# A change to a kernel

A Trainium2 kernel in Tile. Each change is traced through the code before it is run; then its result is given, and at the end why.

## The inputs

From the reference program:

~~~python
D_MODEL = 1024
BATCH = 1
SEQ = 1024
DEPTH = 1
GLA_HEADS = 4
GLA_DK = 64
GLA_DV = 128
GLA_RANK = 16
GLA_GATE_TEMP = 16.0
GLA_CHUNK = 64
GLA_WIDTH = GLA_HEADS * GLA_DV
DIFF_HEADS = 4
DIFF_DH = 64
DIFF_DV = 2 * DIFF_DH
DIFF_WIDTH = DIFF_HEADS * DIFF_DV
Q_BLOCK = 128
MIX_WIDTH = GLA_WIDTH + DIFF_WIDTH
REL_BUCKETS = 32
REL_MAX_DIST = 128
D_FF = 2816
CONV_WIDTH = 3
N_MOD = 6
EPS = 1e-6
IN_SIZES = (
    GLA_HEADS * GLA_DK,
    GLA_HEADS * GLA_DK,
    GLA_WIDTH,
    GLA_WIDTH,
    GLA_RANK,
    GLA_RANK,
    DIFF_HEADS * 2 * DIFF_DH,
    DIFF_HEADS * 2 * DIFF_DH,
    DIFF_WIDTH,
)
IN_TOTAL = sum(IN_SIZES)
kernel_name = "hymba_gla_diffattn_convffn_encoder"
_first_inputs = setup_inputs
_narrow_inputs = setup_inputs
~~~

The reference program's inputs, by name, type and shape:

~~~text
x: float32 [1, 1024, 1024]
c: float32 [1, 1024]
positions: int32 [1, 1024]
w_ada: float32 [1, 1024, 6144]
b_ada: float32 [1, 6144]
attn_norm_w: float32 [1, 1024]
w_in: float32 [1, 1024, 3104]
gla_dec_w_fwd: float32 [1, 16, 256]
gla_dec_b_fwd: float32 [1, 256]
gla_dec_w_bwd: float32 [1, 16, 256]
gla_dec_b_bwd: float32 [1, 256]
gla_norm_w: float32 [1, 512]
diff_lambda_q1: float32 [1, 64]
diff_lambda_k1: float32 [1, 64]
diff_lambda_q2: float32 [1, 64]
diff_lambda_k2: float32 [1, 64]
diff_norm_w: float32 [1, 128]
rel_bias_table: float32 [32, 4]
w_out: float32 [1, 1024, 1024]
ffn_norm_w: float32 [1, 1024]
w_up: float32 [1, 1024, 5632]
conv_w: float32 [1, 3, 5632]
conv_b: float32 [1, 5632]
w_down: float32 [1, 2816, 1024]
final_norm_w: float32 [1024]
~~~

## The kernel

This version passes the check below. Parts that the changes do not touch are left out, as marked.

~~~python
from contextlib import ExitStack
import concourse.bass as bass
import concourse.tile as tile
from concourse import mybir
from concourse.masks import make_identity
from concourse._compat import with_exitstack
F32 = mybir.dt.float32
F32R = mybir.dt.float32r
I32 = mybir.dt.int32
AF = mybir.ActivationFunctionType
ALU = mybir.AluOpType
AX = mybir.AxisListType
PSUM = bass.MemoryType.PSUM
P = 128
L = 1024
D = 1024
KT = D // P
NTT = L // P
TH = 512
GH = 4
DK = 64
DV = 128
RANK = 16
CH = 64
NCH = L // CH
DH_HEADS = 4
BUCKETS = 32
DFF = 2816
NFT = DFF // P
EPS = 1e-6
LAM_INIT = 0.2
INV_SQRT = 0.125
TEMP = 16.0
OFF_QG, OFF_KG, OFF_VG, OFF_RG = 0, 256, 512, 1024
OFF_LRF = 1536
OFF_QD, OFF_KD, OFF_VD = 1568, 2080, 2592
NREL = 2 * L - 1
PITCH = 2 * L
FAST_HEAD = P * (PITCH + 1) + PITCH
GEN0 = DH_HEADS * FAST_HEAD
GEN_BLK = P * PITCH
SK_SIZE = GEN0 + DH_HEADS * NTT * GEN_BLK
STARTS = [-(1 << 24), -90, -63, -45, -31, -22, -15, -11, -7, -6, -5, -4, -3, -2, -1, 0,
          1, 2, 3, 4, 5, 6, 7, 8, 12, 16, 23, 32, 46, 64, 91]
BUCKET_AT = [15, 14, 13, 12, 11, 10, 9, 8, 7, 6, 5, 4, 3, 2, 1, 0,
             17, 18, 19, 20, 21, 22, 23, 24, 25, 26, 27, 28, 29, 30, 31]
def run_all(gen):
    for _ in gen:
        pass
class Filler:
    def __init__(self, gens):
        self.gens = list(gens)
    def step(self, n=1):
        while n > 0 and self.gens:
            try:
                next(self.gens[0])
                n -= 1
            except StopIteration:
                self.gens.pop(0)
    def drain(self):
        while self.gens:
            self.step()
@with_exitstack
def hymba_kernel(ctx, tc, ins, bounds, out):
    nc = tc.nc
    V, S, G, T = nc.vector, nc.scalar, nc.gpsimd, nc.tensor
# ... lines 67 to 72 left out
    cp = ctx.enter_context(tc.tile_pool(name="cp", bufs=1))
    sp = ctx.enter_context(tc.tile_pool(name="sp", bufs=2))
    pp = ctx.enter_context(tc.tile_pool(name="pp", bufs=1, space=PSUM))
    heap = {}
    def open_heap(key, name, n, side, reuse="tile"):
        cm = tc.tile_pool(name=name, bufs=1, side=side, reuse_waits=reuse)
        heap[key] = (cm.__enter__(), n, cm)
    def close_heap(key):
        heap.pop(key)[2].__exit__(None, None, None)
    sk_t = tc.dram_tile([SK_SIZE], F32, name="sk")
    o_d = tc.dram_tile([2, 2, 2 * GH, P, TH], F32, name="o_d")
    lr_d = tc.dram_tile([64, L], F32, name="lr_d")
    gqk_d = tc.dram_tile([2, 2, P, L], F32, name="gqk_d")
    g2_d = tc.dram_tile([GH, 2, P, L], F32, name="g2_d")
    v_d = tc.dram_tile([GH, P, NTT, P], F32, name="v_d")
    r_d = tc.dram_tile([GH, P, L], F32, name="r_d")
    qk_d = tc.dram_tile([DH_HEADS, 2, 2, P, L], F32, name="qk_d")
    N_A, N_B, NRAW, NW = 20, 16, 2, 6
    open_heap("a", "heap_a", N_A, "left")
    open_heap("b", "heap_b", N_B, "right")
    def big(name, dt=F32, shape=None, key="a"):
        pool, n, _ = heap[key]
        return pool.tile(shape or [P, L], dt, name=name, tag="big_" + key, bufs=n)
    def half(name, dt=F32, shape=None, tag="half"):
        return sp.tile(shape or [P, TH], dt, name=name, tag=tag, bufs=5 if tag == "half" else 4)
    def raw_tile(name, shape=None):
        return sp.tile(shape or [P, 4, 256], F32, name=f"raw_{name}", tag="raw", bufs=NRAW)
    def w_tile(name, which, shape):
        return sp.tile(shape, F32R, name=f"w{which}_{name}", tag=f"w{which}", bufs=NW)
    def mm_ps(name, shape=None, tag="mm"):
        return pp.tile(shape or [P, TH], F32, name=name, tag=tag, bufs=2 if tag == "mm" else 1)
    def s_ps(name):
        return pp.tile([P, L], F32, name=name, tag="S", bufs=2)
    def small(name, n=1, bufs=4):
        return sp.tile([P, n], F32, name=name, tag=name.rstrip("0123456789_"), bufs=bufs)
    tsl = lambda i: slice(i * TH, (i + 1) * TH)
    psl = lambda i: slice(i * P, (i + 1) * P)
    F, B = slice(0, DK), slice(DK, P)
    ident = cp.tile([P, P], F32, name="ident")
    make_identity(nc, ident)
    ones = cp.tile([P, P], F32, name="ones")
    G.memset(ones, 1.0)
    inv_dv = cp.tile([P, P], F32, name="inv_dv")
    G.memset(inv_dv, 1.0 / DV)
    eps_c = cp.tile([P, 1], F32, name="eps_c")
    G.memset(eps_c, EPS)
    one_c = cp.tile([P, 1], F32, name="one_c")
    G.memset(one_c, 1.0)
    NPOS = 93
    pos_a = cp.tile([NPOS, 11], I32, name="pos_a")
    pos_b = cp.tile([NPOS, 11], I32, name="pos_b")
# ... lines 124 to 126 left out
    rows1 = cp.tile([81, P], F32, name="rows1")
    vec = lambda ap: ap.rearrange("(n p) -> n p", p=P)
    S.dma_start(out=rows1[0:8], in_=vec(ins["c"][0]))
    S.dma_start(out=rows1[8:16], in_=vec(ins["attn_norm_w"][0]))
    S.dma_start(out=rows1[16:24], in_=vec(ins["ffn_norm_w"][0]))
    S.dma_start(out=rows1[24:72], in_=vec(ins["b_ada"][0]))
    xt = [None] * NTT
    def load_x(t):
        xt[t] = big(f"x{t}")
        nc.sync.dma_start(out=xt[t], in_=x[psl(t), :])
    def load_ada(part, jj, tile_of):
        t = []
        for q in range(2):
            w = tile_of(f"wada{part}_{jj}_{q}")
            nc.sync.dma_start(
                out=w,
                in_=w_ada[tsl(q), part * D + jj * 256: part * D + (jj + 1) * 256]
                .rearrange("(k p) n -> p k n", p=P))
            t.append(w)
        return t
# ... lines 147 to 152 left out
    S.dma_start(out=rows1[72:76], in_=vec(ins["gla_norm_w"][0]))
    S.dma_start(out=rows1[76:77], in_=vec(ins["diff_norm_w"][0]))
    S.dma_start(out=rows1[77:81, 0:DK], in_=ins["gla_dec_b_fwd"][0].rearrange("(h d) -> h d", d=DK))
    S.dma_start(out=rows1[77:81, DK:P], in_=ins["gla_dec_b_bwd"][0].rearrange("(h d) -> h d", d=DK))
    hi_lo = []
    for nm, src in (("a", pos_a), ("b", pos_b)):
        part_i = cp.tile([NPOS, 11], I32, name=f"part_i{nm}")
        hi_f = cp.tile([NPOS, 11], F32, name=f"hi_f{nm}")
        lo_f = cp.tile([NPOS, 11], F32, name=f"lo_f{nm}")
        V.tensor_scalar(out=part_i, in0=src, scalar1=16, scalar2=None, op0=ALU.arith_shift_right)
        V.tensor_copy(out=hi_f, in_=part_i)
        V.tensor_scalar(out=part_i, in0=src, scalar1=65535, scalar2=None, op0=ALU.bitwise_and)
        V.tensor_copy(out=lo_f, in_=part_i)
        hi_lo.append((hi_f, lo_f))
    dpos = cp.tile([NPOS, 11], F32, name="dpos")
    dlo = cp.tile([NPOS, 11], F32, name="dlo")
    V.tensor_tensor(out=dpos, in0=hi_lo[1][0], in1=hi_lo[0][0], op=ALU.subtract)
    V.tensor_tensor(out=dlo, in0=hi_lo[1][1], in1=hi_lo[0][1], op=ALU.subtract)
    V.scalar_tensor_tensor(out=dpos, in0=dpos, scalar=65536.0, in1=dlo, op0=ALU.mult, op1=ALU.add)
    V.tensor_scalar(out=dlo, in0=dpos, scalar1=1.0, scalar2=None, op0=ALU.not_equal)
    nmis = cp.tile([NPOS, 1], F32, name="nmis")
    V.tensor_reduce(out=nmis, in_=dlo, axis=AX.X, op=ALU.max)
    mis_ps = mm_ps("mis_ps")
    T.matmul(mis_ps[0:1, 0:1], nmis, ones[0:NPOS, 0:1], start=True, stop=True)
    flag_f = cp.tile([1, 1], F32, name="flag_f")
    V.tensor_scalar(out=flag_f, in0=mis_ps[0:1, 0:1], scalar1=0.5, scalar2=None, op0=ALU.is_gt)
    flag_i = cp.tile([1, 1], I32, name="flag_i")
    V.tensor_copy(out=flag_i, in_=flag_f)
# ... lines 181 to 186 left out
    cols = cp.tile([P, 81], F32, name="cols")
    cps = mm_ps("cols_ps")
    T.transpose(cps[:, 0:81], rows1, ident[0:81, 0:81])
    V.tensor_copy(out=cols, in_=cps[:, 0:81])
    attn_w, ffn_w, b_ada = cols[:, 8:16], cols[:, 16:24], cols[:, 24:72]
    gla_w, diff_w, dec_b = cols[:, 72:76], cols[:, 76:77], cols[:, 77:81]
    silc = cp.tile([P, 8], F32, name="silc")
    S.activation(silc, cols[:, 0:8], AF.Exp, scale=-1.0)
    V.tensor_scalar(out=silc, in0=silc, scalar1=1.0, scalar2=None, op0=ALU.add)
    V.reciprocal(out=silc, in_=silc)
    V.tensor_tensor(out=silc, in0=silc, in1=cols[:, 0:8], op=ALU.mult)
    modc = cp.tile([P, 48], F32, name="modc")
    a_at = cp.tile([P, KT], F32, name="a_at")
    a_ff = cp.tile([P, KT], F32, name="a_ff")
    sh_at, sh_ff = modc[:, 0:8], modc[:, 24:32]
    def ada_cols(part, jj, tiles, on_pe):
        ps = mm_ps(f"ada_ps{part}_{jj}", tag="at" if on_pe or part == 0 else "mm")
        if on_pe:
            for b in range(2):
                for k in range(KT):
                    T.matmul(ps[:, b:b + 1], tiles[k // 4][:, k % 4, psl(b)], silc[:, k:k + 1],
                             start=(k == 0), stop=(k == KT - 1))
        else:
            acc = sp.tile([P, 256], F32, name=f"acc{part}_{jj}", tag="acc", bufs=2)
            for k in range(KT):
                w = tiles[k // 4][:, k % 4, :]
                if k == 0:
                    V.tensor_scalar(out=acc, in0=w, scalar1=silc[:, 0:1], scalar2=None, op0=ALU.mult)
                else:
                    V.scalar_tensor_tensor(out=acc, in0=w, scalar=silc[:, k:k + 1], in1=acc,
                                           op0=ALU.mult, op1=ALU.add)
            for b in range(2):
                T.matmul(ps[:, b:b + 1], acc[:, psl(b)], ones[:, 0:1], start=True, stop=True)
        c0 = part * 8 + 2 * jj
        V.tensor_tensor(out=modc[:, c0:c0 + 2], in0=ps[:, 0:2], in1=b_ada[:, c0:c0 + 2], op=ALU.add)
    def gen_ada(parts):
        for part in parts:
            for jj in range(4):
                ada_cols(part, jj, load_ada(part, jj, raw_tile), False)
                yield
    def gate_row(part, name):
        row = big(name)
        for j in range(KT):
            ps = mm_ps(f"{name}_ps{j}")
            c = part * 8 + j
            T.matmul(ps[:, 0:P], modc[:, c:c + 1].to_broadcast([P, P]), ident, start=True, stop=True)
            S.copy(out=row[:, psl(j)], in_=ps[:, 0:P])
        return row
    def rstd_of(src, name):
        junk = big(f"junk_{name}")
        ss = small(f"ss_{name}")
        S.activation(junk, src, AF.Square, accum_out=ss)
        lv = small(f"lv_{name}")
        S.activation(lv, ss, AF.Ln, scale=1.0 / D, bias=eps_c)
        rs = small(f"rs_{name}")
        S.activation(rs, lv, AF.Exp, scale=-0.5)
        return rs, junk
    def split(dst_hi, dst_lo, src, lo_eng):
        S.copy(out=dst_hi, in_=src)
        lo_eng.tensor_tensor(out=dst_lo, in0=src, in1=dst_hi.bitcast(F32), op=ALU.subtract)
    def xn_tile(src, name):
        rs, junk = rstd_of(src, name)
        V.tensor_scalar(out=junk, in0=src, scalar1=rs, scalar2=None, op0=ALU.mult)
        return junk
    def mod_T(xn4, j, th, a_col, sh_col, hi, lo, name, lo_eng, tag):
        ps = mm_ps(f"{name}_ps{j}_{th}", tag=tag)
        for i in range(4):
            T.transpose(ps[:, psl(i)], xn4[i][:, psl(j)], ident)
        hf = half(f"{name}_hf{j}_{th}")
        V.tensor_scalar(out=hf, in0=ps, scalar1=a_col[:, j:j + 1], scalar2=sh_col[:, j:j + 1],
                        op0=ALU.mult, op1=ALU.add)
        split(hi, lo, hf, lo_eng)
    def w_chunks(pieces, name, row=None):
        raw = raw_tile(name)
        for off, ap in pieces:
            nc.sync.dma_start(out=raw[:, :, off:off + ap.shape[2]], in_=ap)
        n = max(off + ap.shape[2] for off, ap in pieces)
        res = []
        for c in range(2):
            hi = w_tile(f"{name}_{c}", "hi", [P, 2, 256])
            lo = w_tile(f"{name}_{c}", "lo", [P, 2, 256])
            split(hi[:, :, 0:n], lo[:, :, 0:n], raw[:, 2 * c:2 * c + 2, 0:n], G)
            res.append((hi, lo))
        return res
    def w_rows(ap, row, name, mul_eng):
        raw = raw_tile(name, [P, 2, TH])
        nc.sync.dma_start(out=raw, in_=ap)
        res = []
        for i in range(2):
            hi = w_tile(f"{name}_{i}", "hi", [P, TH])
            lo = w_tile(f"{name}_{i}", "lo", [P, TH])
            mul_eng.tensor_tensor(out=raw[:, i, :], in0=raw[:, i, :], in1=row, op=ALU.mult)
            split(hi, lo, raw[:, i, :], G)
            res.append((hi, lo))
        return res
    def w_in_half(ranges, q, name):
        return w_chunks([(o, w_in[tsl(q), c0:c0 + n].rearrange("(k p) n -> p k n", p=P))
                         for o, c0, n in ranges], f"{name}_{q}")
    def w_in_unit(ranges, name):
        return w_in_half(ranges, 0, name) + w_in_half(ranges, 1, name)
    def wk(chunks, k):
        hi, lo = chunks[k // 2]
        return hi[:, k % 2, :], lo[:, k % 2, :]
    h_hi, h_lo = [None] * KT, [None] * KT
    def mm3(ps, wh, wl, rh, rl, first, last):
        T.matmul(ps, wh, rh, start=first, stop=False)
        T.matmul(ps, wh, rl, start=False, stop=False)
        T.matmul(ps, wl, rh, start=False, stop=last)
    def proj_T(chunks, m, th, name):
        ps = mm_ps(name)
        for k in range(KT):
            hi, lo = wk(chunks, k)
            mm3(ps, hi[:, psl(m)], lo[:, psl(m)], h_hi[k][:, tsl(th)], h_lo[k][:, tsl(th)],
                k == 0, k == KT - 1)
        return ps
    def proj_nat(chunks, tt, name):
        ps = mm_ps(name, [P, TH])
        for k in range(KT):
            hi, lo = wk(chunks, k)
            mm3(ps[:, 0:256], h_hi[k][:, psl(tt)], h_lo[k][:, psl(tt)], hi, lo, k == 0, k == KT - 1)
        return ps
    GQK = lambda pr: [(0, OFF_QG + pr * P, P), (P, OFF_KG + pr * P, P)]
    xn = [xn_tile(xt[t], f"xa{t}") for t in range(4)]
    for t in range(4, NTT):
        load_x(t)
    wl = big("wlr", F32R, [P, KT, 64])
    raw_lr = raw_tile("lr", [P, KT, 32])
    nc.sync.dma_start(out=raw_lr, in_=w_in[:, OFF_LRF:OFF_LRF + 32].rearrange("(k p) n -> p k n", p=P))
    split(wl[:, :, 0:32], wl[:, :, 32:64], raw_lr, V)
    g0 = []
    g0_ps = [s_ps(f"gqk0_ps{m}") for m in range(2)]
    lr_ps = [mm_ps(f"lr_ps{th}") for th in range(2)]
    for jj in range(4):
        if jj > 0:
            ada_tiles[(1, jj)] = load_ada(1, jj, ada_tile)
            ada_tiles[(0, jj)] = load_ada(0, jj, ada_tile)
        if jj % 2 == 0:
            g0 += w_in_half(GQK(0), jj // 2, "gqk0")
        ada_cols(1, jj, ada_tiles[(1, jj)], True)
        ada_cols(0, jj, ada_tiles[(0, jj)], False)
        js = slice(2 * jj, 2 * jj + 2)
        V.scalar_tensor_tensor(out=a_at[:, js], in0=modc[:, 8 + 2 * jj:10 + 2 * jj], scalar=1.0,
                               in1=attn_w[:, js], op0=ALU.add, op1=ALU.mult)
        if jj == 0:
            xn += [xn_tile(xt[t], f"xa{t}") for t in range(4, NTT)]
        for j in (2 * jj, 2 * jj + 1):
            h_hi[j], h_lo[j] = big(f"h_hi{j}", F32R, key="b"), big(f"h_lo{j}", F32R, key="b")
            for th in range(2):
                mod_T(xn[4 * th:4 * th + 4], j, th, a_at, sh_at, h_hi[j][:, tsl(th)], h_lo[j][:, tsl(th)], "h", G, "at" if th else "o")
            hi, lo = wk(g0, j)
            for th in range(2):
                for m in range(2):
                    mm3(g0_ps[m][:, tsl(th)], hi[:, psl(m)], lo[:, psl(m)], h_hi[j][:, tsl(th)],
                        h_lo[j][:, tsl(th)], j == 0, j == KT - 1)
                T.matmul(lr_ps[th][0:64], wl[:, j, :], h_hi[j][:, tsl(th)], start=(j == 0), stop=False)
                T.matmul(lr_ps[th][0:64], wl[:, j, :], h_lo[j][:, tsl(th)], start=False, stop=(j == KT - 1))
    def evac_gqk(ps, pr, which, th):
        o = half(f"gqk{pr}_{which}_{th}")
        S.activation(o, ps, AF.Copy, scale=INV_SQRT if which == 0 else 1.0)
        nc.sync.dma_start(out=gqk_d[which, pr, :, tsl(th)], in_=o)
    for th in range(2):
        o = half(f"lr{th}")
        S.copy(out=o[0:64], in_=lr_ps[th][0:64])
        nc.sync.dma_start(out=lr_d[:, tsl(th)], in_=o[0:64])
    for m in range(2):
        for th in range(2):
            evac_gqk(g0_ps[m][:, tsl(th)], 0, m, th)
    def bias_tables():
        tabr = cp.tile([2 * BUCKETS, DH_HEADS], F32, name="tabr")
        S.dma_start(out=tabr[0:BUCKETS], in_=tab_in)
        S.dma_start(out=tabr[BUCKETS:2 * BUCKETS], in_=tab_in)
        bnd = cp.tile([2 * BUCKETS, 2], F32, name="bnd")
        S.dma_start(out=bnd, in_=bounds)
        tabs = half("tabs", F32R, [P, DH_HEADS, P])[0:2 * BUCKETS]
        V.tensor_scalar(out=tabr, in0=tabr, scalar1=-1.0, scalar2=None, op0=ALU.mult)
        S.copy(out=tabs, in_=tabr.unsqueeze(2).to_broadcast([2 * BUCKETS, DH_HEADS, P]))
        lo_sl = slice(BUCKETS, 2 * BUCKETS)
        V.tensor_tensor(out=tabs[lo_sl],
                        in0=tabr[lo_sl].unsqueeze(2).to_broadcast([BUCKETS, DH_HEADS, P]),
                        in1=tabs[lo_sl].bitcast(F32), op=ALU.subtract)
        oh = []
        for c in range(2):
            io = big(f"io{c}", I32)
            G.iota(io[0:64], pattern=[[1, L]], base=c * L - (L - 1), channel_multiplier=0)
            fo = big(f"fo{c}")
            V.tensor_copy(out=fo[0:64], in_=io[0:64])
            ge = big(f"ge{c}")
            V.tensor_scalar(out=ge[0:64], in0=fo[0:64], scalar1=bnd[:, 0:1], scalar2=None, op0=ALU.is_ge)
            o = big(f"oh{c}", F32R)
            V.scalar_tensor_tensor(out=o[0:64], in0=fo[0:64], scalar=bnd[:, 1:2], in1=ge[0:64],
                                   op0=ALU.is_lt, op1=ALU.mult)
            oh.append(o)
        for h in range(DH_HEADS):
            for c in range(2):
                tb = big(f"tb{h}_{c}")
                ps = s_ps(f"tb_ps{h}_{c}")
                for n in range(2):
                    T.matmul(ps[:, tsl(n)], tabs[:, h, :], oh[c][0:64, tsl(n)], start=True, stop=True)
                S.copy(out=tb, in_=ps)
                w = L if c == 0 else L - 1
                base = h * FAST_HEAD + c * L
                dst = sk_t[base:base + P * (PITCH + 1)].rearrange("(p r) -> p r", r=PITCH + 1)[:, 0:w]
                nc.sync.dma_start(out=dst, in_=tb[:, 0:w])
    def load_bias(h, qb):
        t = big(f"bias{h}_{qb}")
        f_off = h * FAST_HEAD + (L - 1) - P * qb
        g_off = GEN0 + (h * NTT + qb) * GEN_BLK
        off = nc.s_assert_within(f_off + gen * (g_off - f_off), 0, SK_SIZE - GEN_BLK,
                                 skip_runtime_bounds_check_because="both offsets are constants of the shapes")
        src = sk_t[bass.ds(off, GEN_BLK)].rearrange("(p r) -> p r", r=PITCH)[:, 0:L]
        nc.sync.dma_start(out=t, in_=src)
        return t
    lam_r = cp.tile([1, 4, DK], F32, name="lam_r")
    for i, nm in enumerate(("diff_lambda_q1", "diff_lambda_k1", "diff_lambda_q2", "diff_lambda_k2")):
        S.dma_start(out=lam_r[:, i, :], in_=ins[nm])
    lam_p = cp.tile([1, 2, DK], F32, name="lam_p")
    V.tensor_tensor(out=lam_p, in0=lam_r[:, 0::2, :], in1=lam_r[:, 1::2, :], op=ALU.mult)
    lam_s = cp.tile([1, 2], F32, name="lam_s")
    V.tensor_reduce(out=lam_s, in_=lam_p, axis=AX.X, op=ALU.add)
    S.activation(lam_s, lam_s, AF.Exp)
    lam_v = cp.tile([1, 1], F32, name="lam_v")
    V.scalar_tensor_tensor(out=lam_v, in0=lam_s[:, 0:1], scalar=LAM_INIT, in1=lam_s[:, 1:2],
                           op0=ALU.add, op1=ALU.subtract)
    lam_ps = mm_ps("lam_ps")
    T.matmul(lam_ps[:, 0:1], ones[0:1, :], lam_v, start=True, stop=True)
    nlam = cp.tile([P, 1], F32, name="nlam")
    V.tensor_scalar(out=nlam, in0=lam_ps[:, 0:1], scalar1=-1.0, scalar2=None, op0=ALU.mult)
    dw08 = cp.tile([P, 1], F32, name="dw08")
    V.tensor_scalar(out=dw08, in0=diff_w, scalar1=1.0 - LAM_INIT, scalar2=None, op0=ALU.mult)
    vd = {}
    qk = {}
    def gen_vd(pr):
        ch = w_in_unit([(0, OFF_VD + pr * 256, 256)], f"vd{pr}")
        yield
        tiles = []
        for g in range(2):
            hi = big(f"vd_hi{pr}_{g}", F32R, [P, 4, 256])
            lo = big(f"vd_lo{pr}_{g}", F32R, [P, 4, 256])
            tiles.append((hi, lo))
        vd[pr] = tiles
        for tt in range(NTT):
            ps = proj_nat(ch, tt, f"vd_ps{pr}_{tt}")
            hi, lo = tiles[tt // 4]
            S.copy(out=hi[:, tt % 4, :], in_=ps[:, 0:256])
            V.tensor_tensor(out=lo[:, tt % 4, :], in0=ps[:, 0:256], in1=hi[:, tt % 4, :].bitcast(F32),
                            op=ALU.subtract)
            if tt % 2 == 1:
                yield
    def gen_qk(h):
        ch = w_in_unit([(0, OFF_QD + h * P, P), (P, OFF_KD + h * P, P)], f"qk{h}")
        yield
        for which in range(2):
            for th in range(2):
                ps = proj_T(ch, which, th, f"qk_ps{h}_{which}_{th}")
                hi = half(f"qk_hi{h}_{which}_{th}", F32R)
                lo = half(f"qk_lo{h}_{which}_{th}", F32R)
                if which == 0:
                    S.activation(hi, ps, AF.Copy, scale=-INV_SQRT)
                    V.scalar_tensor_tensor(out=lo, in0=ps, scalar=-INV_SQRT, in1=hi.bitcast(F32),
                                           op0=ALU.mult, op1=ALU.subtract)
                else:
                    S.copy(out=hi, in_=ps)
                    V.tensor_tensor(out=lo, in0=ps, in1=hi.bitcast(F32), op=ALU.subtract)
                nc.sync.dma_start(out=qk_d[h, which, 0, :, tsl(th)], in_=hi.bitcast(F32))
                nc.sync.dma_start(out=qk_d[h, which, 1, :, tsl(th)], in_=lo.bitcast(F32))
                yield
    def load_qk(h):
        qs = [big(f"qs{h}_{m}", F32R) for m in range(2)]
        k1 = [big(f"k1{h}_{m}", F32R) for m in range(2)]
        k2 = [big(f"k2{h}_{m}", F32R) for m in range(2)]
        for m in range(2):
            ms = slice(m * DK, (m + 1) * DK)
            for t, which, swap in ((qs[m], 0, 0), (k1[m], 1, 0), (k2[m], 1, 1)):
                for p in range(2):
                    nc.sync.dma_start(out=t[p * DK:(p + 1) * DK].bitcast(F32), in_=qk_d[h, which, p ^ swap, ms, :])
        qk[h] = (qs, k1, k2)
    def gen_gqk(pr):
        ch = w_in_unit(GQK(pr), f"gqk{pr}")
        yield
        for which in range(2):
            for th in range(2):
                evac_gqk(proj_T(ch, which, th, f"gqk_ps{pr}_{which}_{th}"), pr, which, th)
                yield
    def gen_gv(pr):
        ch = w_in_unit([(0, OFF_VG + pr * 256, 256)], f"gv{pr}")
        yield
        for t2 in range(NTT // 2):
            o = half(f"gv{pr}_{t2}", shape=[P, 2, 256])
            for i in range(2):
                ps = proj_nat(ch, 2 * t2 + i, f"gv_ps{pr}_{t2}_{i}")
                S.copy(out=o[:, i, :], in_=ps[:, 0:256])
            for i in range(2):
                nc.sync.dma_start(out=v_d[2 * pr + i, :, 2 * t2:2 * t2 + 2, :], in_=o[:, :, psl(i)])
            yield
    def gen_gr(pr):
        ch = w_in_unit([(0, OFF_RG + pr * 256, 256)], f"gr{pr}")
        yield
        for i in range(2):
            for th in range(2):
                ps = proj_T(ch, i, th, f"gr_ps{pr}_{i}_{th}")
                r = half(f"gr{pr}_{i}_{th}")
                S.activation(r, ps, AF.Exp, scale=-1.0)
                V.tensor_scalar(out=r, in0=r, scalar1=1.0, scalar2=None, op0=ALU.add)
                V.reciprocal(out=r, in_=r)
                V.tensor_tensor(out=r, in0=r, in1=ps, op=ALU.mult)
                nc.sync.dma_start(out=r_d[2 * pr + i, :, tsl(th)], in_=r)
                yield
    def head_norm(o_ps, w_col, k, th, r_t, name, htag, ptag):
        sq = half(f"sq_{name}", tag=htag)
        S.activation(sq, o_ps, AF.Square)
        ms = mm_ps(f"ms_{name}", tag=ptag)
        T.matmul(ms, inv_dv, sq, start=True, stop=True)
        rs = half(f"rsn_{name}", tag=htag)
        S.activation(rs, ms, AF.Ln, bias=eps_c)
        S.activation(rs, rs, AF.Exp, scale=-0.5)
        V.scalar_tensor_tensor(out=rs, in0=o_ps, scalar=w_col, in1=rs, op0=ALU.mult, op1=ALU.mult)
        if r_t is not None:
            G.tensor_tensor(out=rs, in0=rs, in1=r_t, op=ALU.mult)
        hi = half(f"ohi_{name}", F32R, tag=htag)
        lo = half(f"olo_{name}", F32R, tag=htag)
        split(hi, lo, rs, G)
        nc.sync.dma_start(out=o_d[th, 0, k], in_=hi.bitcast(F32))
        nc.sync.dma_start(out=o_d[th, 1, k], in_=lo.bitcast(F32))
# ... lines 510 to 512 left out
    def att_probs(h, qb):
        qs, k1, k2 = qk[h]
        bias = load_bias(h, qb)
        pr, zs = [], []
        for m in range(2):
            s = s_ps(f"s{h}_{qb}_{m}")
            for n in range(2):
                T.matmul(s[:, tsl(n)], qs[m][:, psl(qb)], k1[m][:, tsl(n)], start=True, stop=False)
                T.matmul(s[:, tsl(n)], qs[m][:, psl(qb)], k2[m][:, tsl(n)], start=False, stop=True)
            t = big(f"p{h}_{qb}_{m}")
            mx = small(f"mx_{h}_{qb}_{m}", bufs=6)
            V.tensor_tensor_reduce(out=t, in0=s, in1=bias, scale=1.0, scalar=3.0e38,
                                   op0=ALU.add, op1=ALU.min, accum_out=mx)
            z = small(f"z_{h}_{qb}_{m}", bufs=8)
            S.activation(t, t, AF.Exp, scale=-1.0, bias=mx, accum_out=z)
            pr.append(t)
            zs.append(z)
        pend_p[(h, qb)] = (pr, zs)
    def att_T(h, qb):
        pr, zs = pend_p.pop((h, qb))
        r0 = small(f"ra_{h}_{qb}")
        r1 = small(f"rb_{h}_{qb}")
        V.reciprocal(out=r1, in_=zs[1])
        V.tensor_tensor(out=r1, in0=r1, in1=nlam, op=ALU.mult)
        S.activation(pr[1], pr[1], AF.Copy, scale=r1)
        V.reciprocal(out=r0, in_=zs[0])
        a = pr[0]
        V.scalar_tensor_tensor(out=a, in0=a, scalar=r0, in1=pr[1], op0=ALU.mult, op1=ALU.add)
        if qb % 2 == 0:
            aT_of[(h, qb // 2)] = [(big(f"aTh{h}_{qb}_{g}", F32R, [P, 4, 256]),
                                    big(f"aTl{h}_{qb}_{g}", F32R, [P, 4, 256])) for g in range(2)]
        aT = aT_of[(h, qb // 2)]
        hsl = psl(qb % 2)
        for g in range(2):
            ps = mm_ps(f"aT_ps{h}_{qb}_{g}", [P, 4, P], "at")
            for i in range(4):
                T.transpose(ps[:, i, :], a[:, psl(4 * g + i)], ident)
            hi, lo = aT[g]
            S.copy(out=hi[:, :, hsl], in_=ps)
            V.tensor_tensor(out=lo[:, :, hsl], in0=ps, in1=hi[:, :, hsl].bitcast(F32), op=ALU.subtract)
    def att_out(h, u):
        vt = vd[h // 2]
        hs = psl(h % 2)
        th = u // 2
        if u % 2 == 0:
            o_of[(h, th)] = mm_ps(f"o{h}_{th}", tag="o")
        o_ps = o_of[(h, th)]
        us = slice((u % 2) * 256, (u % 2 + 1) * 256)
        aT = aT_of.pop((h, u))
        for k in range(KT):
            vh, vl = vt[k // 4]
            ah, al = aT[k // 4]
            mm3(o_ps[:, us], vh[:, k % 4, hs], vl[:, k % 4, hs], ah[:, k % 4, :], al[:, k % 4, :],
                k == 0, k == KT - 1)
        if u % 2 == 1:
            head_norm(o_ps, dw08, GH + h, th, None, f"d{h}_{th}", "ahalf", "at")
    dc_all = cp.tile([P, GH, NCH], F32, name="dc_all")
    def gla_decay_consts():
        dec = half("dec", F32, [P, GH, P])[0:64]
        G.memset(dec, 0.0)
        for r in range(2):
            for i, nm in enumerate(("gla_dec_w_fwd", "gla_dec_w_bwd")):
                nc.sync.dma_start(
                    out=dec[32 * r + 16 * i:32 * r + 16 * (i + 1), :, i * DK:(i + 1) * DK],
                    in_=ins[nm][0].rearrange("r (h d) -> r h d", d=DK))
        rmask = big("rmask", F32, [P, NCH, CH])
        G.memset(rmask, 1.0)
        G.memset(rmask[F, :, 0:1], 0.0)
        G.memset(rmask[B, :, CH - 1:CH], 0.0)
        lr = big("lrT")[0:64]
        nc.sync.dma_start(out=lr, in_=lr_d)
        return dec, rmask.rearrange("p n c -> p (n c)"), lr
    def gen_gla_pre(h, gdc):
        dec, rm, lr = gdc
        pr, hh = h // 2, h % 2
        z = s_ps(f"gz{h}")
        for n in range(2):
            T.matmul(z[:, tsl(n)], dec[:, h, :], lr[:, tsl(n)], start=True, stop=True)
        ab = big(f"gab{h}")
        la = big(f"gla{h}")
        S.activation(ab, z, AF.Abs, bias=dec_b[:, h:h + 1])
        S.activation(ab, ab, AF.Exp, scale=-1.0)
        S.activation(ab, ab, AF.Ln, bias=one_c)
        V.tensor_scalar(out=la, in0=z, scalar1=dec_b[:, h:h + 1], scalar2=0.0, op0=ALU.add, op1=ALU.min)
        G.tensor_tensor(out=la, in0=la, in1=ab, op=ALU.subtract)
        yield
        V.tensor_tensor_scan(out=ab[F], data0=rm[F], data1=la[F], initial=0.0, op0=ALU.mult, op1=ALU.add)
        V.tensor_tensor_scan(out=ab[B, ::-1], data0=rm[B, ::-1], data1=la[B, ::-1], initial=0.0,
                             op0=ALU.mult, op1=ALU.add)
        S.activation(la, ab, AF.Exp, scale=1.0 / TEMP)
        S.activation(ab, ab, AF.Exp, scale=-1.0 / TEMP)
        eqv = la.rearrange("p (n c) -> p n c", c=CH)
        V.tensor_copy(out=dc_all[F, h, :], in_=eqv[F, :, CH - 1])
        V.tensor_copy(out=dc_all[B, h, :], in_=eqv[B, :, 0])
        yield
        for i, e in enumerate((la, ab)):
            t = big(f"gqk_s{h}_{i}")
            for b in range(2):
                nc.sync.dma_start(out=t[b * DK:(b + 1) * DK], in_=gqk_d[i, pr, hh * DK:(hh + 1) * DK, :])
            G.tensor_tensor(out=t, in0=t, in1=e, op=ALU.mult)
            nc.sync.dma_start(out=g2_d[h, i], in_=t)
            yield
    def gla_mask_consts():
        mtmp = half("mtmp")
        mf_f, mb_f = mtmp[:, 0:P], mtmp[:, P:2 * P]
        G.memset(mtmp, 1.0)
        G.affine_select(out=mf_f, in_=mf_f, pattern=[[1, P]], base=0, channel_multiplier=-1,
                        compare_op=ALU.is_ge, fill=0.0)
        G.memset(mf_f[F, DK:P], 0.0)
        G.affine_select(out=mb_f, in_=mb_f, pattern=[[-1, P]], base=-1, channel_multiplier=1,
                        compare_op=ALU.is_ge, fill=0.0)
        G.memset(mb_f[B, 0:DK], 0.0)
        mf = cp.tile([P, P], I32, name="mf")
        mb = cp.tile([P, P], I32, name="mb")
        V.tensor_copy(out=mf, in_=mf_f)
        V.tensor_copy(out=mb, in_=mb_f)
        att2 = cp.tile([P, 4, P], F32, name="att2")
        G.memset(att2, 0.0)
        return mf, mb, att2
    def gen_gla(h, gmc):
        mf, mb, att2 = gmc
        q2, k2 = big(f"gq{h}", key="g"), big(f"gk{h}", key="g")
        nc.sync.dma_start(out=k2, in_=g2_d[h, 1])
        vt = big(f"gv{h}", F32, [P, NTT, P], "g")
        nc.sync.dma_start(out=vt, in_=v_d[h])
        nc.sync.dma_start(out=q2, in_=g2_d[h, 0])
        dc = dc_all[:, h, :]
        us = [big(f"gu{h}_{g}", shape=[P, 8, P], key="g") for g in range(2)]
        for g in range(2):
            kn = half(f"kn{h}_{g}", shape=[P, 4, P])
            kps = mm_ps(f"kn_ps{h}_{g}", [P, 4, P])
            for i in range(4):
                T.transpose(kps[:, i, :], k2[:, psl(4 * g + i)], ident)
            S.copy(out=kn, in_=kps)
            for e in range(2):
                ups = mm_ps(f"u_ps{h}_{g}_{e}", [P, 4, P])
                es = slice(e * DK, (e + 1) * DK)
                for i in range(4):
                    T.matmul(ups[:, i, :], kn[es, i, :], vt[es, 4 * g + i, :], start=True, stop=True)
                V.tensor_tensor(out=us[g][:, e::2, :], in0=ups,
                                in1=dc[:, 8 * g + e:8 * g + 8:2].unsqueeze(2).to_broadcast([P, 4, P]),
                                op=ALU.mult)
            yield
        st = [big(f"gs{h}_{g}", shape=[P, 8, P], key="g") for g in range(2)]
        G.memset(st[0][F, 0, :], 0.0)
        G.memset(st[1][B, 7, :], 0.0)
        sl = lambda ar, n, r: ar[n // 8][r, n % 8, :]
        for n in range(NCH - 1):
            V.scalar_tensor_tensor(out=sl(st, n + 1, F), in0=sl(st, n, F), scalar=dc[F, n:n + 1],
                                   in1=sl(us, n, F), op0=ALU.mult, op1=ALU.add)
            m = NCH - 1 - n
            V.scalar_tensor_tensor(out=sl(st, m - 1, B), in0=sl(st, m, B), scalar=dc[B, m:m + 1],
                                   in1=sl(us, m, B), op0=ALU.mult, op1=ALU.add)
            if n in (4, 9):
                yield
        yield
        r_t = big(f"gr{h}", key="g")
        nc.sync.dma_start(out=r_t, in_=r_d[h])
        for th in range(2):
            pf = mm_ps(f"pf{h}_{th}", [P, 4, P])
            pb = mm_ps(f"pb{h}_{th}", [P, 4, P])
            for i in range(4):
                cs = psl(4 * th + i)
                T.matmul(pf[:, i, :], k2[F, cs], q2[F, cs], start=True, stop=True)
                T.matmul(pb[:, i, :], k2[B, cs], q2[B, cs], start=True, stop=True)
            at = att2
            V.copy_predicated(at, mf.unsqueeze(1).to_broadcast([P, 4, P]), pf)
            V.copy_predicated(at, mb.unsqueeze(1).to_broadcast([P, 4, P]), pb)
            o_ps = mm_ps(f"go{h}_{th}")
            for i in range(4):
                tt = 4 * th + i
                T.matmul(o_ps[:, psl(i)], vt[:, tt, :], at[:, i, :], start=True, stop=False)
                for e in range(2):
                    n = 2 * tt + e
                    T.matmul(o_ps[:, i * P + e * CH:i * P + (e + 1) * CH], st[n // 8][:, n % 8, :],
                             q2[:, n * CH:(n + 1) * CH], start=False, stop=(e == 1))
            head_norm(o_ps, gla_w[:, h:h + 1], h, th, r_t[:, tsl(th)], f"g{h}_{th}", "half", "mm")
            yield
    bias_tables()
    gdc = gla_decay_consts()
    pre = Filler([gen_gla_pre(h, gdc) for h in range(GH)])
    first = Filler([gen_gqk(1), gen_qk(0), gen_vd(0)])
    while first.gens:
        first.step(1)
        pre.step(1)
    pre.drain()
    gmc = gla_mask_consts()
    seq = [(h, qb) for h in range(DH_HEADS) for qb in range(NTT)]
    proj = {0: [gen_qk(1), gen_gv(0), gen_gr(0)], 1: [gen_vd(1), gen_qk(2), gen_qk(3), gen_gv(1), gen_gr(1)]}
    ada = Filler([gen_ada([2, 4, 3, 5])])
    gla = Filler([gen_gla(h, gmc) for h in range(GH)])
    fl = None
    load_qk(0)
    for i in range(len(seq) + 1):
        if i < len(seq):
            h, qb = seq[i]
            if qb == 0 and h > 0:
                if fl is not None:
                    fl.drain()
                    ada.step(2)
                if h == 2:
                    close_heap("b")
                    open_heap("g", "heap_g", N_B, "right")
                load_qk(h)
            att_probs(h, qb)
        if i > 0:
            h, qb = seq[i - 1]
            if qb == 0:
                fl = Filler(proj.get(h, []))
            att_T(h, qb)
            if h < 2:
                fl.step(2 if h == 0 else 3)
                if qb % 2 == 0:
                    ada.step(2)
            else:
                gla.step(2)
            if qb % 2 == 1:
                att_out(h, qb // 2)
    ada.drain()
    gla.drain()
    close_heap("g")
    close_heap("a")
    open_heap("a", "heap_c", N_A + N_B, "left")
    V.scalar_tensor_tensor(out=a_ff, in0=modc[:, 32:40], scalar=1.0, in1=ffn_w, op0=ALU.add, op1=ALU.mult)
    g_a = gate_row(2, "g_a")
    cw = cp.tile([P, 176], F32, name="cw")
    rr = ins["conv_w"][0].rearrange("t (f p) -> (t f) p", p=P)
    cb = ins["conv_b"][0].rearrange("(f p) -> f p", p=P)
    for i in range(2):
        rows2 = half(f"rows2_{i}")[0:88, 0:P]
        if i == 0:
            S.dma_start(out=rows2, in_=rr[0:88])
        else:
            S.dma_start(out=rows2[0:44], in_=rr[88:132])
            S.dma_start(out=rows2[44:88], in_=cb)
        ps = mm_ps(f"cw_ps{i}")
        T.transpose(ps[:, 0:88], rows2, ident[0:88, 0:88])
        V.tensor_copy(out=cw[:, 88 * i:88 * (i + 1)], in_=ps[:, 0:88])
    x1 = []
    h2 = {}
    for th in range(2):
        oT = {}
        for hp2 in range(GH):
            for c in range(2):
                t = big(f"oT{th}_{hp2}_{c}", F32R, [P, 2, TH])
                nc.sync.dma_start(out=t.bitcast(F32), in_=o_d[th, c, 2 * hp2:2 * hp2 + 2].rearrange("k p n -> p k n"))
                oT[(hp2, c)] = t
        for t in range(4 * th, 4 * th + 4):
            xx = big(f"x1_{t}")
            nc.sync.dma_start(out=xx, in_=x[psl(t), :])
            x1.append(xx)
        xn4 = []
        for d in range(2):
# ... lines 766 to 794 left out
        us = [s_ps(f"u{f}_{b}") for b in range(2)]
        for th, b in ((0, 0), (0, 1), (1, 0), (1, 1)) if f == 0 else ((0, 0), (1, 0), (0, 1), (1, 1)):
# ... lines 797 to 801 left out
        tt = []
# ... lines 803 to 813 left out
        V.tensor_tensor(out=tt[0], in0=tt[0], in1=tt[1], op=ALU.mult)
# ... lines 815 to 851 left out
def general_bias(tc, big, cp, posr, tab_in, sk_t):
    nc = tc.nc
    V = nc.vector
    pk = big("gb_pk", I32)
    nc.sync.dma_start(out=pk, in_=posr.to_broadcast([P, L]))
    pq = cp.tile([P, NTT], I32, name="gb_pq")
    nc.sync.dma_start(out=pq, in_=posr[0].rearrange("(n p) -> p n", p=P))
    tabb = cp.tile([P, BUCKETS, DH_HEADS], F32, name="gb_tab")
    nc.sync.dma_start(out=tabb, in_=tab_in.rearrange("b h -> (b h)").unsqueeze(0).to_broadcast([P, BUCKETS * DH_HEADS])
                      .rearrange("p (b h) -> p b h", h=DH_HEADS))
    V.tensor_scalar(out=tabb, in0=tabb, scalar1=-1.0, scalar2=None, op0=ALU.mult)
    def parts(src, i, hf, lf):
        V.tensor_scalar(out=i, in0=src, scalar1=16, scalar2=None, op0=ALU.arith_shift_right)
        V.tensor_copy(out=hf, in_=i)
        V.tensor_scalar(out=i, in0=src, scalar1=65535, scalar2=None, op0=ALU.bitwise_and)
        V.tensor_copy(out=lf, in_=i)
    kh, kl, lo, hi, w = [big(f"gb_{n}") for n in ("kh", "kl", "lo", "hi", "w")]
    bs = [big(f"gb_b{h}") for h in range(DH_HEADS)]
    parts(pk, lo.bitcast(I32), kh, kl)
    qi = cp.tile([P, NTT], I32, name="gb_qi")
    qh = cp.tile([P, NTT], F32, name="gb_qh")
    ql = cp.tile([P, NTT], F32, name="gb_ql")
    parts(pq, qi, qh, ql)
    for qb in range(NTT):
        V.tensor_scalar(out=lo, in0=kl, scalar1=ql[:, qb:qb + 1], scalar2=None, op0=ALU.subtract)
        V.tensor_scalar(out=hi, in0=kh, scalar1=qh[:, qb:qb + 1], scalar2=None, op0=ALU.subtract)
        V.tensor_scalar(out=w, in0=lo, scalar1=0.0, scalar2=None, op0=ALU.is_lt)
        V.scalar_tensor_tensor(out=lo, in0=w, scalar=65536.0, in1=lo, op0=ALU.mult, op1=ALU.add)
        V.tensor_tensor(out=hi, in0=hi, in1=w, op=ALU.subtract)
        V.tensor_scalar(out=w, in0=hi, scalar1=32767.5, scalar2=None, op0=ALU.is_gt)
        V.scalar_tensor_tensor(out=hi, in0=w, scalar=-65536.0, in1=hi, op0=ALU.mult, op1=ALU.add)
        V.tensor_scalar(out=w, in0=hi, scalar1=-32768.5, scalar2=None, op0=ALU.is_lt)
        V.scalar_tensor_tensor(out=hi, in0=w, scalar=65536.0, in1=hi, op0=ALU.mult, op1=ALU.add)
        V.scalar_tensor_tensor(out=hi, in0=hi, scalar=65536.0, in1=lo, op0=ALU.mult, op1=ALU.add)
# ... lines 886 to 896 left out
_INS = ["x", "c", "positions", "w_ada", "b_ada", "attn_norm_w", "w_in", "gla_dec_w_fwd", "gla_dec_b_fwd",
# ... lines 898 to 900 left out
def bucket_bounds():
    import numpy as np
    b = np.zeros((2 * BUCKETS, 2), np.float32)
    b[:, 0] = 1e9
    b[:, 1] = 1e9
    for i, (s, k) in enumerate(zip(STARTS, BUCKET_AT)):
        e = STARTS[i + 1] if i + 1 < len(STARTS) else 1 << 24
        for r in (0, BUCKETS):
            b[r + k] = (s - 0.5, e - 0.5)
    return b
def kernel(**inputs):
# ... lines 912 to 917 left out
    for name in _INS:
        a = _np.ascontiguousarray(inputs[name])
        arrays[f"in_{name}_dram"] = a
        aps[name] = nc.dram_tensor(f"in_{name}_dram", a.shape, _mybir.dt.from_np(a.dtype), kind="ExternalInput").ap()
    bnd = bucket_bounds()
    arrays["in_bounds_dram"] = bnd
    b_ap = nc.dram_tensor("in_bounds_dram", bnd.shape, _mybir.dt.from_np(bnd.dtype), kind="ExternalInput").ap()
    o_ap = nc.dram_tensor("out_0_dram", (1, L, D), F32, kind="ExternalOutput").ap()
# ... lines 926 to 930 left out
~~~

## The check

Each version is built for the chip and then run in the instruction-level simulator with its race detector on. The run must end, and the outputs must be finite and agree with the reference within bounds. A version can fail by a data race, a semaphore race, a deadlock, NaN or inf, wrong values, a read of memory that it has not written, or a refusal by the build. The simulator fills memory that was never written with NaN and refuses most reads of bytes that still belong to an earlier tile. Tile gives a tile its slot at its first write; tiles of one tag take their slots in the order in which the code first writes them, while other ready work may be reordered; a deadlock over slots is found when the kernel is built.

## Change 1, to the kernel above

~~~diff
--- before.py
+++ after.py
@@ -86,6 +86,7 @@
     g2_d = tc.dram_tile([GH, 2, P, L], F32, name="g2_d")
     v_d = tc.dram_tile([GH, P, NTT, P], F32, name="v_d")
     r_d = tc.dram_tile([GH, P, L], F32, name="r_d")
+    vd_d = tc.dram_tile([2, 2, P, NTT, 256], F32, name="vd_d")
     qk_d = tc.dram_tile([DH_HEADS, 2, 2, P, L], F32, name="qk_d")
     N_A, N_B, NRAW, NW = 20, 16, 2, 6
     open_heap("a", "heap_a", N_A, "left")
@@ -232,8 +233,9 @@
             T.matmul(ps[:, 0:P], modc[:, c:c + 1].to_broadcast([P, P]), ident, start=True, stop=True)
             S.copy(out=row[:, psl(j)], in_=ps[:, 0:P])
         return row
-    def rstd_of(src, name):
-        junk = big(f"junk_{name}")
+    def rstd_of(src, name, junk=None):
+        if junk is None:
+            junk = big(f"junk_{name}")
         ss = small(f"ss_{name}")
         S.activation(junk, src, AF.Square, accum_out=ss)
         lv = small(f"lv_{name}")
@@ -306,33 +308,40 @@
             mm3(ps[:, 0:256], h_hi[k][:, psl(tt)], h_lo[k][:, psl(tt)], hi, lo, k == 0, k == KT - 1)
         return ps
     GQK = lambda pr: [(0, OFF_QG + pr * P, P), (P, OFF_KG + pr * P, P)]
-    xn = [xn_tile(xt[t], f"xa{t}") for t in range(4)]
-    for t in range(4, NTT):
-        load_x(t)
+    def xn_in_place(t):
+        junk = half(f"sqx{t}").bitcast(mybir.dt.bfloat16)
+        rs, _ = rstd_of(xt[t], f"xa{t}", junk)
+        V.tensor_scalar(out=xt[t], in0=xt[t], scalar1=rs, scalar2=None, op0=ALU.mult)
+    for t in range(4):
+        xn_in_place(t)
     wl = big("wlr", F32R, [P, KT, 64])
     raw_lr = raw_tile("lr", [P, KT, 32])
     nc.sync.dma_start(out=raw_lr, in_=w_in[:, OFF_LRF:OFF_LRF + 32].rearrange("(k p) n -> p k n", p=P))
     split(wl[:, :, 0:32], wl[:, :, 32:64], raw_lr, V)
     g0 = []
+    g0 += w_in_half(GQK(0), 0, "gqk0")
+    for t in range(4, NTT):
+        load_x(t)
     g0_ps = [s_ps(f"gqk0_ps{m}") for m in range(2)]
     lr_ps = [mm_ps(f"lr_ps{th}") for th in range(2)]
     for jj in range(4):
         if jj > 0:
             ada_tiles[(1, jj)] = load_ada(1, jj, ada_tile)
             ada_tiles[(0, jj)] = load_ada(0, jj, ada_tile)
-        if jj % 2 == 0:
-            g0 += w_in_half(GQK(0), jj // 2, "gqk0")
+        if jj == 1:
+            g0 += w_in_half(GQK(0), 1, "gqk0")
         ada_cols(1, jj, ada_tiles[(1, jj)], True)
         ada_cols(0, jj, ada_tiles[(0, jj)], False)
         js = slice(2 * jj, 2 * jj + 2)
         V.scalar_tensor_tensor(out=a_at[:, js], in0=modc[:, 8 + 2 * jj:10 + 2 * jj], scalar=1.0,
                                in1=attn_w[:, js], op0=ALU.add, op1=ALU.mult)
         if jj == 0:
-            xn += [xn_tile(xt[t], f"xa{t}") for t in range(4, NTT)]
+            for t in range(4, NTT):
+                xn_in_place(t)
         for j in (2 * jj, 2 * jj + 1):
             h_hi[j], h_lo[j] = big(f"h_hi{j}", F32R, key="b"), big(f"h_lo{j}", F32R, key="b")
             for th in range(2):
-                mod_T(xn[4 * th:4 * th + 4], j, th, a_at, sh_at, h_hi[j][:, tsl(th)], h_lo[j][:, tsl(th)], "h", G, "at" if th else "o")
+                mod_T(xt[4 * th:4 * th + 4], j, th, a_at, sh_at, h_hi[j][:, tsl(th)], h_lo[j][:, tsl(th)], "h", G, "at" if th else "o")
             hi, lo = wk(g0, j)
             for th in range(2):
                 for m in range(2):
@@ -418,20 +427,26 @@
     def gen_vd(pr):
         ch = w_in_unit([(0, OFF_VD + pr * 256, 256)], f"vd{pr}")
         yield
+        for t2 in range(NTT // 2):
+            hi = half(f"vd_hi{pr}_{t2}", F32R, [P, 2, 256])
+            lo = half(f"vd_lo{pr}_{t2}", F32R, [P, 2, 256])
+            for i in range(2):
+                ps = proj_nat(ch, 2 * t2 + i, f"vd_ps{pr}_{t2}_{i}")
+                S.copy(out=hi[:, i, :], in_=ps[:, 0:256])
+                V.tensor_tensor(out=lo[:, i, :], in0=ps[:, 0:256], in1=hi[:, i, :].bitcast(F32), op=ALU.subtract)
+            nc.sync.dma_start(out=vd_d[pr, 0, :, 2 * t2:2 * t2 + 2, :], in_=hi.bitcast(F32))
+            nc.sync.dma_start(out=vd_d[pr, 1, :, 2 * t2:2 * t2 + 2, :], in_=lo.bitcast(F32))
+            yield
+    def load_vd(pr):
         tiles = []
         for g in range(2):
-            hi = big(f"vd_hi{pr}_{g}", F32R, [P, 4, 256])
-            lo = big(f"vd_lo{pr}_{g}", F32R, [P, 4, 256])
-            tiles.append((hi, lo))
+            ab = []
+            for c in range(2):
+                t = big(f"vd{pr}_{g}_{c}", F32R, [P, 4, 256])
+                nc.sync.dma_start(out=t.bitcast(F32), in_=vd_d[pr, c, :, 4 * g:4 * g + 4, :])
+                ab.append(t)
+            tiles.append(tuple(ab))
         vd[pr] = tiles
-        for tt in range(NTT):
-            ps = proj_nat(ch, tt, f"vd_ps{pr}_{tt}")
-            hi, lo = tiles[tt // 4]
-            S.copy(out=hi[:, tt % 4, :], in_=ps[:, 0:256])
-            V.tensor_tensor(out=lo[:, tt % 4, :], in0=ps[:, 0:256], in1=hi[:, tt % 4, :].bitcast(F32),
-                            op=ALU.subtract)
-            if tt % 2 == 1:
-                yield
     def gen_qk(h):
         ch = w_in_unit([(0, OFF_QD + h * P, P), (P, OFF_KD + h * P, P)], f"qk{h}")
         yield
@@ -528,7 +543,7 @@
             pr.append(t)
             zs.append(z)
         pend_p[(h, qb)] = (pr, zs)
-    def att_T(h, qb):
+    def att_T(h, qb, on_pool):
         pr, zs = pend_p.pop((h, qb))
         r0 = small(f"ra_{h}_{qb}")
         r1 = small(f"rb_{h}_{qb}")
@@ -537,7 +552,11 @@
         S.activation(pr[1], pr[1], AF.Copy, scale=r1)
         V.reciprocal(out=r0, in_=zs[0])
         a = pr[0]
-        V.scalar_tensor_tensor(out=a, in0=a, scalar=r0, in1=pr[1], op0=ALU.mult, op1=ALU.add)
+        if on_pool:
+            S.activation(a, a, AF.Copy, scale=r0)
+            G.tensor_tensor(out=a, in0=a, in1=pr[1], op=ALU.add)
+        else:
+            V.scalar_tensor_tensor(out=a, in0=a, scalar=r0, in1=pr[1], op0=ALU.mult, op1=ALU.add)
         if qb % 2 == 0:
             aT_of[(h, qb // 2)] = [(big(f"aTh{h}_{qb}_{g}", F32R, [P, 4, 256]),
                                     big(f"aTl{h}_{qb}_{g}", F32R, [P, 4, 256])) for g in range(2)]
@@ -629,15 +648,15 @@
         att2 = cp.tile([P, 4, P], F32, name="att2")
         G.memset(att2, 0.0)
         return mf, mb, att2
-    def gen_gla(h, gmc):
+    def gen_gla(h, gmc, key):
         mf, mb, att2 = gmc
-        q2, k2 = big(f"gq{h}", key="g"), big(f"gk{h}", key="g")
+        q2, k2 = big(f"gq{h}", key=key), big(f"gk{h}", key=key)
         nc.sync.dma_start(out=k2, in_=g2_d[h, 1])
-        vt = big(f"gv{h}", F32, [P, NTT, P], "g")
+        vt = big(f"gv{h}", F32, [P, NTT, P], key)
         nc.sync.dma_start(out=vt, in_=v_d[h])
         nc.sync.dma_start(out=q2, in_=g2_d[h, 0])
         dc = dc_all[:, h, :]
-        us = [big(f"gu{h}_{g}", shape=[P, 8, P], key="g") for g in range(2)]
+        us = [big(f"gu{h}_{g}", shape=[P, 8, P], key=key) for g in range(2)]
         for g in range(2):
             kn = half(f"kn{h}_{g}", shape=[P, 4, P])
             kps = mm_ps(f"kn_ps{h}_{g}", [P, 4, P])
@@ -653,7 +672,7 @@
                                 in1=dc[:, 8 * g + e:8 * g + 8:2].unsqueeze(2).to_broadcast([P, 4, P]),
                                 op=ALU.mult)
             yield
-        st = [big(f"gs{h}_{g}", shape=[P, 8, P], key="g") for g in range(2)]
+        st = [big(f"gs{h}_{g}", shape=[P, 8, P], key=key) for g in range(2)]
         G.memset(st[0][F, 0, :], 0.0)
         G.memset(st[1][B, 7, :], 0.0)
         sl = lambda ar, n, r: ar[n // 8][r, n % 8, :]
@@ -666,7 +685,7 @@
             if n in (4, 9):
                 yield
         yield
-        r_t = big(f"gr{h}", key="g")
+        r_t = big(f"gr{h}", key=key)
         nc.sync.dma_start(out=r_t, in_=r_d[h])
         for th in range(2):
             pf = mm_ps(f"pf{h}_{th}", [P, 4, P])
@@ -690,26 +709,28 @@
             yield
     bias_tables()
     gdc = gla_decay_consts()
-    pre = Filler([gen_gla_pre(h, gdc) for h in range(GH)])
-    first = Filler([gen_gqk(1), gen_qk(0), gen_vd(0)])
-    while first.gens:
-        first.step(1)
-        pre.step(1)
-    pre.drain()
     gmc = gla_mask_consts()
+    ada = Filler([gen_ada([2, 4, 3, 5])])
+    proj = Filler([gen_gv(0), gen_gr(0), gen_gqk(1), gen_qk(0), gen_vd(0)])
+    side = Filler([gen_gla_pre(0, gdc), gen_gla_pre(1, gdc), gen_gla(0, gmc, "a"), gen_gla(1, gmc, "a"),
+                   gen_gla_pre(2, gdc), gen_gla_pre(3, gdc)])
+    n = 0
+    while proj.gens:
+        proj.step(1)
+        side.step(1 if n < 8 else 2)
+        n += 1
+    side.drain()
+    proj_of = {0: [gen_qk(1), gen_gv(1), gen_gr(1)], 1: [gen_vd(1), gen_qk(2), gen_qk(3)]}
+    gla = Filler([gen_gla(2, gmc, "g"), gen_gla(3, gmc, "g")])
     seq = [(h, qb) for h in range(DH_HEADS) for qb in range(NTT)]
-    proj = {0: [gen_qk(1), gen_gv(0), gen_gr(0)], 1: [gen_vd(1), gen_qk(2), gen_qk(3), gen_gv(1), gen_gr(1)]}
-    ada = Filler([gen_ada([2, 4, 3, 5])])
-    gla = Filler([gen_gla(h, gmc) for h in range(GH)])
     fl = None
+    load_vd(0)
     load_qk(0)
     for i in range(len(seq) + 1):
         if i < len(seq):
             h, qb = seq[i]
             if qb == 0 and h > 0:
-                if fl is not None:
-                    fl.drain()
-                    ada.step(2)
+                fl.drain()
                 if h == 2:
                     close_heap("b")
                     open_heap("g", "heap_g", N_B, "right")
@@ -718,14 +739,15 @@
         if i > 0:
             h, qb = seq[i - 1]
             if qb == 0:
-                fl = Filler(proj.get(h, []))
-            att_T(h, qb)
+                if h == 2:
+                    load_vd(1)
+                fl = Filler(proj_of.get(h, []))
+            att_T(h, qb, h >= 2 and qb % 2 == 1)
             if h < 2:
-                fl.step(2 if h == 0 else 3)
-                if qb % 2 == 0:
-                    ada.step(2)
+                fl.step(2)
+                ada.step(1)
             else:
-                gla.step(2)
+                gla.step(1)
             if qb % 2 == 1:
                 att_out(h, qb // 2)
     ada.drain()
~~~

### Trace

**Step 1. Inventory, in diff order.**
- DRAM tile `vd_d` [2, 2, P, 8, 256] F32 is added.
- `rstd_of` takes an optional `junk`.
- `xn_in_place` replaces `xn_tile` for the first norm. Its scratch is a `half` tile seen as bf16, and `xt[t]` is overwritten.
- `w_in_half(GQK(0), 0)` moves before the second x loads, and half 1 moves from jj=2 to jj=1.
- `mod_T` reads `xt`.
- `gen_vd` spills through `half` tiles to `vd_d`, and `load_vd` brings four `big_a` tiles back.
- `att_T` gains a GpSimd branch.
- `gen_gla` takes a heap key.
- The driver loops are rewritten: gla heads 0 and 1 run on heap `a` before attention, heads 2 and 3 on `g`. The `load_vd` calls and step counts are new.

**Step 2. The bf16 scratch.** `half` gives [P, 512] F32, which is 2048 bytes per partition. Seen as bf16 that is 1024 elements, matching `src` [P, 1024]. Does the sum of squares lose precision? `ss` is F32, and the Trainium skill (ScalarE activation tables) states that the accumulator output adds the fp32 results, so bf16 rounding touches only the discarded `junk`. The destination is SBUF, so the PSUM narrow-write rule does not apply. A size-changing `bitcast` does not occur elsewhere in the printed code. The byte counts agree, but the call remains a small residual risk.

**Step 3. In-place normalisation.** `S.activation(junk, src, ...)` reads `xt[t]`, then `rs` is formed from `ss`, then `V.tensor_scalar(out=xt[t], in0=xt[t], scalar1=rs, ...)` writes it. The Vector write has a true dependency on `rs`, hence on the Square. Input and output patterns are identical, not shifted, so the two-port split of the range does no harm. `mod_T` at jj=0 reads all eight tiles. Tiles 0 to 3 are normalised before the loop and tiles 4 to 7 under `if jj == 0:` ahead of the `for j` loop. Later x data comes from a fresh DMA into `x1_{t}`, so the raw values are not needed.

**Step 4. Chunks of g0.** `wk(g0, j)` takes `g0[j // 2]`. Trips j=0..3 need entries 0 and 1, both made before the loop. j=4 needs entry 2, appended at jj=1. Four hi and four lo tiles live against `NW` = 6. `raw` has two slots, and each chunk raw dies at its splits. `ada_tile` is in left-out lines. Its loads preceded a `w_in_half` at jj=2 in the old loop and now do so at jj=1, with the same pattern.

**Step 5. Count of the pre-attention loop.** `proj` yields five times per generator: gv0 at n=0..4, gr0 at n=5..9, gqk1 at n=10..14, qk0 at n=15..19, vd0 at n=20..24. `side` advances once for n<8, then twice. A `gen_gla_pre` yields 4 times and a `gen_gla` 2+2+1+2 = 7.
- n=0..7: pre0 and pre1. They read `gqk_d` pair 0, written by the earlier `evac_gqk` calls.
- n=8: gla0 steps 1 and 2 read `v_d[0]`, complete at n=4, and `g2_d[0]`, written by pre0.
- n=10: gla0 steps 5 and 6. Step 6 loads `r_d[0]`, whose halves are written at n=6 and n=7.
- n=11: gla0 step 7 and gla1 step 1.
- n=14: gla1 steps 6 and 7. `r_d[1]` was written at n=8 and n=9.
- n=15: pre2 steps 1 and 2. n=16: its steps 3 and 4 read `gqk_d[i, 1]`, written at n=11..14.
- n=17 and 18: pre3.

Each DRAM read is therefore traced after its writer, and the tile framework supplies the completion wait between the two DMAs.

**Step 6. Slots of `big_a` in that loop.** Could 20 slots run out? `rmask` and `lrT` stay live through pre3, which is 2. One gla head holds gq, gk, gv, two gu, two gs and gr, which is 8. Two heads overlapping in time would make 18. pre generators hold at most ab, la and two loads. `proj` takes none from this heap. These counts stay within the 20 slots, so a slot cycle is unlikely.

**Step 7. The `half` tag, five slots.** `dec` stays live until pre3, leaving four. `mtmp` dies at the two `V.tensor_copy` calls. `head_norm` first-writes sq, rs, hi, lo, four in all, and sq dies at the `ms` matmul. `gen_vd` needs hi and lo per step, each ending at its own DMA. No `half` tile other than `dec` crosses a yield, so no cycle forms.

**Step 8. PSUM.** `mm` 2 banks, `at` 1, `o` 1, `S` 2×2: eight, unchanged. In `gen_gla`, pf and pb die at `copy_predicated` before `o_ps` must have a bank, and ms then takes the second. `lr_ps` and `g0_ps` are evacuated before this loop.

**Step 9. Spill of vd.** Write: `vd_d[pr, 0, :, 2*t2:2*t2+2, :]` from [P, 2, 256], with t2=0..3 covering token tiles 0..7. Read: `4*g:4*g+4` into [P, 4, 256], tuple (hi, lo). `att_out` takes `vt[k // 4]` and column `k % 4`, which is the same token tile. The F32R tiles are filled through `bitcast(F32)` with values already rounded as F32R and their remainders, as `load_qk` does.

**Step 10. Attention driver.** At h=0, `fl` is made at i=1 and takes 14 of 15 steps by i=7; `fl.drain()` at i=8 finishes before `load_qk(1)`. At h=1 the same drain at i=16 completes vd1, qk2 and qk3 before `close_heap("b")`, so the h tiles have no later reader. gla heads 0 and 1 never touched `b`. `fl` is set whenever h>0, so dropping the None test is harmless. `ada.step(1)` runs 16 times for 16 yields, and `ada.drain()` follows.

`load_vd(1)` comes at i=17, after `att_out(1, 3)` at i=16, and `att_out(2, 0)` comes at i=18. At that point vd 4 + qk 6 + two pending pairs 4 + aT 4 = 18. The next bias and probability tiles can wait on `att_T`, which needs no new slot at odd qb. gla2 and gla3 take 16 slots of `g`, with reads of `v_d[2..3]` and `r_d[2..3]` written by gv1 and gr1 during h=0.

**Step 11. GpSimd branch.** `S.activation(a, a, AF.Copy, scale=r0)` is followed by `G.tensor_tensor(out=a, in0=a, in1=pr[1], op=ALU.add)`. All operands are SBUF, F32 and 128 partitions, so GpSimd's ban on PSUM is respected. `r0` precedes the activation through `V.reciprocal`. The value r0·a + pr[1] is the same up to one rounding.

**Step 12. Forecast.** No printed line leaves a read without a prior writer or a slot cycle. The riskiest new access is gla0's read of `r_d[0]` at n=10, closed by `nc.sync.dma_start(out=r_d[2 * pr + i, :, tsl(th)], in_=r)` at n=6 and n=7. The bf16 view of a `half` tile is the remaining doubt. A pass is expected.

Verdict before the run: it passes the check (chance of passing: 83 in 100).

### Result

The version passed the check.

## Why change 1 passed

A near version produced NaN or inf:

~~~text
NonfiniteError: v_d_71 has 32768 nan elements, 25%
~~~

From that version to this one:

~~~diff
--- before.py
+++ after.py
@@ -712,10 +712,12 @@
     gmc = gla_mask_consts()
     ada = Filler([gen_ada([2, 4, 3, 5])])
-    proj = Filler([gen_gqk(1), gen_gv(0), gen_gr(0), gen_qk(0), gen_vd(0)])
-    side = Filler([gen_gla_pre(0, gdc), gen_gla_pre(1, gdc), gen_gla_pre(2, gdc), gen_gla_pre(3, gdc),
-                   gen_gla(0, gmc, "a"), gen_gla(1, gmc, "a")])
+    proj = Filler([gen_gv(0), gen_gr(0), gen_gqk(1), gen_qk(0), gen_vd(0)])
+    side = Filler([gen_gla_pre(0, gdc), gen_gla_pre(1, gdc), gen_gla(0, gmc, "a"), gen_gla(1, gmc, "a"),
+                   gen_gla_pre(2, gdc), gen_gla_pre(3, gdc)])
+    n = 0
     while proj.gens:
         proj.step(1)
-        side.step(2)
+        side.step(1 if n < 8 else 2)
+        n += 1
     side.drain()
     proj_of = {0: [gen_qk(1), gen_gv(1), gen_gr(1)], 1: [gen_vd(1), gen_qk(2), gen_qk(3)]}
~~~

The easiest place to break is the order in which the code writes producers and consumers that meet through DRAM. `gen_gla` issues `nc.sync.dma_start(out=vt, in_=v_d[h])` in its first step and needs all four `t2` pieces from `gen_gv(0)`. Dependencies follow the traced order, so a load traced before its store has no writer to wait for. This rule comes from the code and how accesses are tracked; the message shows the effect.

Here `gen_gv(0)` comes first. It stores `v_d` at n=1..4, and `side.step(1 if n < 8 else 2)` keeps head 0's load back until n=8. `r_d[0]` is stored at n=6 and 7 and read at n=10. Pair 1 of `gqk_d` is stored at n=11..14 and first read at n=16.

In the near version `gen_gqk(1)` took n=0..4, so `gen_gv(0)` stored at n=6..9. `side.step(2)` finished the 16 pre steps at n=7 and started `gen_gla(0, ...)` at n=8, before `t2`=3 was stored. That piece is 2 of 8 token tiles: 128·2·128 = 32768 of 131072 elements, the message's 25%. By the same count its `r_d[0]` load at n=10 also preceded the stores at n=11 and 12; no message shows that.

On a chip. No chip run of this version is shown, and a pass in the simulator leaves that open.

The trace in hindsight. The forecast was right. Step 5 decided it: it counted every yield and placed the `v_d`, `r_d` and pair-1 `gqk_d` reads after their stores, and its numbers recount correctly. Step 12 called the `r_d[0]` read the riskiest. The near run failed on `v_d`, which step 5 had also closed, and the smallest gap from store to load inside that loop is pair 1 of `gqk_d`, n=14 to n=16. The pass settles the doubt about the size-changing `bitcast` to bfloat16 for the build and simulator. Step 4 touched `ada_tile`, whose lines are left out.

To carry over. When generators that pass data through DRAM tiles are reordered or stepped at new rates, count the yields and check that every piece of a tile is stored in traced order before the step that loads the whole of it.
